# A change to a kernel

A Trainium2 kernel in raw Bass. Each change is traced through the code before it is run; then its result is given, and at the end why.

## The inputs

From the reference program:

~~~python
D_MODEL = 1024
BATCH = 1
SEQ = 512
DEPTH = 2
MIX_WIDTH = D_MODEL
A_HEADS = 4
A_HEAD_DIM = MIX_WIDTH // 2 // A_HEADS
A_WIDTH = A_HEADS * A_HEAD_DIM
B_HEADS = 4
B_HEAD_DIM = MIX_WIDTH // 2 // B_HEADS
B_WIDTH = B_HEADS * B_HEAD_DIM
IN_AB = A_WIDTH + 2 * B_WIDTH
CONV_WIDTH = 31
POOL_WINDOWS = (2, 4, 8, 16)
C_GROUPS = len(POOL_WINDOWS)
C_GROUP_DIM = D_MODEL // C_GROUPS
D_FF = int(math.ceil((8 * D_MODEL / 3) / 256) * 256)
N_EVEN = (DEPTH + 1) // 2
N_ODD = DEPTH // 2
RMS_EPS = 1e-6
LN_EPS = 1e-5
GRID_W = 64
CTX_LEN = 256
N_MIXERS = 2
BLOCK = 128
WINDOW = 128
HEAD_DIM = 64
A_HEADS_2 = D_MODEL // HEAD_DIM
A_KV_HEADS = max(1, A_HEADS_2 // 8)
B_HEADS_2 = D_MODEL // (2 * HEAD_DIM)
D_FF_2 = 4 * D_MODEL
N_MOD = 6
ROPE_BASE = 10000.0
SUBLN_EPS = 1e-5
NEG_INF = -1e30
DEEPNORM_ALPHA = (2 * DEPTH) ** 0.25
DEEPNORM_BETA = (8 * DEPTH) ** -0.25
N_A_LAYERS = (DEPTH + 1) // 2
N_B_LAYERS = DEPTH // 2
_drawn_inputs = setup_inputs
def setup_inputs(seed=0):
    out = dict(first_inputs(seed))
    for name, value in second_inputs(seed + 1).items():
        if name != "x":
            out[name + "_2"] = value
    return out
def setup_inputs(seed=0):
    import zlib
    import numpy as np
    out = dict(_drawn_inputs(seed))
    spreads = {}
    factors = {'conv_b': 3.7,
     'conv_ln_b': 7.282,
     'ctx_2': 3.409,
     'b_ada_2': 3.13,
     'a_wq_2': 5.403,
     'a_wk_2': 5.316,
     'a_sink_2': 8.0,
     'b_lq1_2': 64.0,
     'b_lk1_2': 64.0,
     'b_lq2_2': 8.0,
     'b_lk2_2': 64.0,
     'b_subln_g_2': 8.0}
    for name, (base, spread) in spreads.items():
        noise = np.random.default_rng([zlib.crc32(name.encode()), seed]).standard_normal(out[name].shape)
        drawn = base * np.exp(spread * noise) if base else spread * noise
        out[name] = __import__('jax').numpy.asarray(drawn.astype(out[name].dtype))
    for name, factor in factors.items():
        out[name] = (out[name] * factor).astype(out[name].dtype)
    return out
~~~

## The kernel

This version passes the check below. Parts that the changes do not touch are left out, as marked.

~~~python
import math
from contextlib import ExitStack
import numpy as np
import concourse.bass as bass
import concourse.mybir as mybir
F32 = mybir.dt.float32
F32R = mybir.dt.float32r
BF16 = mybir.dt.bfloat16
ALU = mybir.AluOpType
ACT = mybir.ActivationFunctionType
AX_X = mybir.AxisListType.X
P = 128
D = 1024
KT = D // P
T = 512
C = 256
TT = T + C
BLK = 2048
HALF = BLK // 2
RING = 3
QT = T // P
NTT = TT // P
DH = 64
HEADS_A = 4
# ... lines 25 to 32 stand in the diff
ML_IT = D_FF2 // 256
N_MOD = 6
ADA_PAIRS = N_MOD * D // 512
RMS_EPS = 1e-6
LN_EPS = 1e-5
N_SMALL = 2
ALPHA = 4.0 ** 0.25
LAM_INIT = 0.8 - 0.6 * math.exp(-0.3)
SCALE = DH ** -0.5
NEG = -1e30
# ... lines 43 to 45 left out
Q_TILES = [*range(QT, NTT), *range(QT)]
UNITS = [(e, n, h) for e in range(2) for n in Q_TILES for h in range(4)]
N_UNITS = len(UNITS)
LEAD = 3
# ... lines 50 to 52 left out
X_ONLY = [(0, T)]
X_CTX = [(0, T), (T, C)]
PASSES = {"l1": [(0, 1)], "l2": [(0,), (1,)], "l3": [(0,)], "n5": [(0, 1)]}
B_WIN = 0
B_WOUT = B_WIN + 6
FF_BLOCKS = 5 * FF_IT + 2
B_FF = [B_WOUT + 4, B_WOUT + 4 + FF_BLOCKS + 1]
B_POOL = B_FF[0] + FF_BLOCKS
# ... lines 61 to 71 left out
    for first in B_FF:
        at = b - first
# ... lines 74 to 80 left out
SPLITS = [0]
# ... lines 82 to 96 left out
def build(nc, ins, out):
    ctx = ExitStack()
    with ctx:
# ... lines 100 to 102 left out
        def share(signal, phases):
            before = 0
            for phase, n in phases.items():
                shared[f"{phase}_{signal}"] = (signal, before)
                before += n
        with_ctx = ["l1", "l2"]
        norms = ["n1", "n2", "n3", "n4", "n5", "l1", "l2", "l3", "l4"]
        tiles = {n: KT for n in norms}
        share("sq", tiles)
        share("sum", tiles)
        share("std", {n: 2 if n in with_ctx else 1 for n in norms})
# ... lines 114 to 120 stand in the diff
        share("res", {"n5": KT, "l1": KT, "l2": KT, "l3": KT, "l4": KT})
        for kind, steps in (("ff", FF_IT), ("ml", ML_IT)):
            pair = (kind + "0", kind + "1")
            for signal in ("silu" if kind == "ff" else "relu", "mul", "hi", "h"):
                for n, phase in enumerate(pair):
                    shared[f"{phase}_{signal}"] = (f"{kind}_{signal}", 2 * steps * n)
            for n, phase in enumerate(pair):
                shared[f"{phase}_up"] = (f"{kind}_up", (2 if kind == "ff" else 1) * steps * n)
                shared[f"{phase}_down"] = (f"{kind}_down", (KT - 2) * steps * n)
                shared[f"{phase}_dfree"] = (f"{kind}_dfree", (KT * steps + 8) * n)
        for n in range(2):
            shared[f"ff{n}_ada"] = ("ada", ADA_PAIRS * n)
            shared[f"ff{n}_sel"] = ("ada_sel", ADA_PAIRS * n)
            shared[f"ff{n}_arow"] = ("ada_row", 2 * ADA_PAIRS * n)
        sems = {}
        def sem(name):
            name = shared.get(name, (name, 0))[0]
            if name not in sems:
                sems[name] = ctx.enter_context(nc.semaphore(name))
            return sems[name]
        def when(name, count):
# ... lines 142 to 147 stand in the diff
        Alo = sb("Alo", [P, KT, TT], F32R)
        whi = sb("whi", [P, RING, BLK], F32R)
        raw = sb("raw", [P, RING, BLK])
        wlo = nc.alloc_sbuf_tensor_at("wlo", [P, RING, BLK], F32R, offset=nc.sbuf_base - 4 * RING * BLK)
        tmp = sb("tmp", [P, 4, TT])
        std = sb("std", [P, TT])
        std_r = nc.alloc_sbuf_tensor_at("std_r", [P, TT], F32R, offset=nc.sbuf_base - 4 * TT)
        rstd = sb("rstd", [P, TT])
        rstd_r = nc.alloc_sbuf_tensor_at("rstd_r", [P, TT], F32R, offset=nc.sbuf_base - 4 * TT)
        vec = sb("vec", [P, N_VEC])
        ident = sb("ident", [P, P])
        ones = sb("ones", [P, P])
        epsr = sb("epsr", [P, 3])
# ... lines 161 to 167 left out
        sm = sb("sm", [P, 8, 8])
        hnorm = sb("hnorm", [P, 2, 8 * QT])
        maskb = sb("maskb", [P, 3, P], BF16)
        ARENA = 16128
        arena = sb("arena", [P, ARENA])
        arena_at = nc.sbuf_base - 4 * ARENA
        def carve(at, *shape):
            n = int(np.prod(shape))
            assert at + n <= ARENA, (at, shape)
            a = arena[:, at:at + n]
            if len(shape) == 2:
                a = a.rearrange("p (a b) -> p a b", a=shape[0])
            if len(shape) == 3:
                a = a.rearrange("p (a b c) -> p a b c", a=shape[0], b=shape[1])
            return a, at + n
        hhi = nc.alloc_sbuf_tensor_at("hhi", [P, 3, 2, TT], F32R, offset=arena_at)
        hlo = nc.alloc_sbuf_tensor_at("hlo", [P, 3, 2, TT], F32R, offset=arena_at + 4 * 6 * TT)
        H_END = 12 * TT
        csil, _ = carve(ARENA - KT * ADA_GROUP, KT, ADA_GROUP)
        halves, HALVES_END = carve(H_END, 2, TT)
        dft, at = carve(0, 2, QT, T)
        upad, at = carve(at, 4, UP)
        conv, at = carve(at, 4, T)
        pf, at = carve(at, 4, T)
        zz, at = carve(at, 2, QT * 256)
        csd, at = carve(at, 256)
# ... lines 194 to 205 stand in the diff
        sinq, at = carve(at, T)
        masks, base = carve(at, 2, P)
        swapA = halves[:, :, 0:T]
        vT = tmp[:, 1, :]
        kh, kl = std_r, rstd_r
        probA = [tmp[:, i, 0:641] for i in (2, 3, 0, 1)]
        ptA0, at = carve(O_END, 5, T)
        vcur, at = carve(at, NTT, DH)
        assert at <= H_END
        kd, at = carve(base, 2, TT)
        vA, at = carve(at, NTT, P)
        q01 = nc.alloc_sbuf_tensor_at("q01", [P, 2, TT], F32R, offset=arena_at + 4 * H_END)
        q23 = nc.alloc_sbuf_tensor_at("q23", [P, 2, TT], F32R, offset=arena_at + 4 * at)
        assert at + 2 * TT <= ARENA
        ptA1 = nc.alloc_sbuf_tensor_at("ptA1", [P, 5, T], F32, offset=Ahi_at)
        ptA = [ptA0, ptA1]
        qs = [q23[:, 0, :], q23[:, 1, :], q01[:, 0, :], q01[:, 1, :], *(Ahi[:, 4 + h, :] for h in range(4))]
        rot = tmp[:, 0:2, :]
# ... lines 224 to 226 left out
        aT, at = carve(O_END, NTT, T)
        assert at <= H_END
        vB, at = carve(H_END, NTT, 256)
        assert at == HALVES_END
        q0 = nc.alloc_sbuf_tensor_at("q0", [P, KT, TT], F32R, offset=arena_at)
        at = base - 2 * P
# ... lines 233 to 237 left out
        ps = ctx.enter_context(nc.psum_tensor("ps", [P, 8, 512], F32))
        psf = ps[:, :, :].rearrange("p b n -> p (b n)")
# ... lines 240 to 245 left out
        def v(name, i, n=1):
            a = _cols[name][0] + i
            return vec[:, a:a + n]
# ... lines 249 to 252 left out
        def _(sp):
            def load_small(name, dst):
                sp.dma_start(dst, ins[name]).then_inc(sem("small"), 16)
            def load(b, slot, half):
                sp.dma_start(raw[:, slot, half * HALF:(half + 1) * HALF],
                             ins["stream"][b, :, half * HALF:(half + 1) * HALF]).then_inc(sem(f"raw{slot}{half}"), 16)
            for h in range(2):
                sp.dma_start(X[:, 4 * h:4 * h + 4, 0:T], ins["xT"][:, 4 * h:4 * h + 4, :]).then_inc(sem(f"x{h}"), 16)
            sp.dma_start(vec[:, :], ins["vec"]).then_inc(sem("vec"), 16)
# ... lines 262 to 266 left out
            sp.dma_start(dft.rearrange("p a b c -> p (a b c)"), ins["dft"]).then_inc(sem("dft"), 16)
            sp.dma_start(ident[:, :], ins["ident"]).then_inc(sem("tables"), 16)
            sp.dma_start(X[:, :, T:TT], ins["ctxT"]).then_inc(sem("tables"), 16)
            with sp.Fori(1, N_BLOCKS // RING) as i:
                for s in range(RING):
                    for half in range(2):
                        sp.wait_ge(*when("w_used", 2 * RING * i + (2 * (s - RING) + half + 1)))
                        load(RING * i + s, s, half)
            for b in range(N_BLOCKS // RING * RING, N_BLOCKS):
                for half in range(2):
                    sp.wait_ge(*when("w_used", 2 * (b - RING) + half + 1))
                    load(b, b % RING, half)
            for h in range(2):
                sp.wait_ge(*when("l4_res", 4 * h + 4))
                sp.dma_start(out[:, 4 * h:4 * h + 4, :], X[:, 4 * h:4 * h + 4, 0:T]).then_inc(sem("stored"), 16)
            sp.wait_ge(*when("stored", 32))
        @block.gpsimd
        def _(pool):
            def split(s, half, loaded, nth):
                part = slice(half * HALF, (half + 1) * HALF)
                pool.wait_ge(*when(f"raw{s}{half}", loaded))
                pool.sem_inc(sem("w_turn"), 1)
                pool.tensor_scalar(whi[:, s, part], raw[:, s, part], 1.0, 1.0, ALU.mult, ALU.mult).then_inc(sem("w_hi"), 1)
                pool.wait_ge(*when("w_hi", nth))
                pool.tensor_tensor(wlo[:, s, part], raw[:, s, part], whi[:, s, part], ALU.subtract).then_inc(sem("w_split"), 1)
# ... lines 292 to 294 left out
            def split_run(first, end):
# ... lines 296 to 300 left out
                for b in range(first, a * RING):
                    split_block(b)
                with pool.Fori(0, z - a) as i:
                    for s in range(RING):
                        split_block(a * RING + s, 2 * RING * i, i)
                for b in range(z * RING, end):
                    split_block(b)
            def split_swiglu(f):
                B0 = B_FF[f]
                for b in (B0 + 2, B0 + 3):
                    split_block(b)
                with pool.Fori(0, FF_IT // 3) as p:
                    for s in range(3):
                        for b in (1, 3, 4):
                            split_block(B0 + 4 + 5 * s + b, FF_SPLITS * p, 5 * p)
                for i in range(FF_IT // 3 * 3, FF_IT - 1):
                    for b in (1, 3, 4):
                        split_block(B0 + 4 + 5 * i + b)
# ... lines 319 to 331 stand in the diff
                for u in range(N_UNITS):
                    e, n, h = UNITS[u]
                    pool.wait_ge(*when("denA", N_UNITS * g + u + 1))
                    pool.sem_inc(sem("pool_turn"), 1)
                    prob = probA[u % 4][:, 0:len(keys(n)) * P]
                    pool.tensor_scalar(prob, prob, sm[:, u % 8, 2:3], 1.0, ALU.mult, ALU.mult).then_inc(sem("pA"), 1)
            def norm_residual(name, use, cols):
                width = sum(n for _, n in cols)
                pool.wait_ge(*when(f"{name}_m", len(cols) * KT))
                for i in range(KT + 1):
                    if i < KT:
                        pool.tensor_tensor(X[:, i, 0:width], X[:, i, 0:width], rstd[:, 0:width], ALU.mult).then_inc(sem(f"{name}_y"), 1)
                    if i >= 1:
                        pool.wait_ge(*when(f"{name}_y", i))
                        pool.tensor_scalar(X[:, i - 1, 0:width], X[:, i - 1, 0:width], rg[:, use, i - 1:i], rb[:, use, i - 1:i], ALU.mult,
                                           ALU.add).then_inc(sem(f"{name}_res"), 1)
# ... lines 348 to 355 left out
        def _(pe):
            def product(dst, cols, b, off, rhs, k, kn):
                mm = None
                for w, part in ((whi, 0), (whi, 1), (wlo, 0)):
                    for c, (c0, n) in enumerate(cols):
                        mm = pe.matmul(dst[c], w[:, b % RING, off:off + P], rhs(k, part, c0, n),
                                       start=(k == 0 and w is whi and part == 0), stop=(k == kn - 1 and w is wlo))
                return mm
            def a_rhs(k, part, c0, n):
                return (Ahi, Alo)[part][:, k, c0:c0 + n]
            def h_rhs(slot):
                return lambda k, part, c0, n: (hhi, hlo)[part][:, slot, k, c0:c0 + n]
            def columns(name, blocks, cols, dsts, ready=None):
                for k in range(KT):
                    if ready:
                        pe.wait_ge(*when(ready, k + 1))
                    for n, (ws, at) in enumerate(blocks):
                        if k % 4 == 0:
                            pe.wait_ge(*when("w_split", ws + (k // 4 + 1)))
                        for j in range(2):
# ... lines 376 to 378 left out
                            if j == 1 and k == 3 and n == 0:
                                mm.then_inc(sem("w_used"), 1)
                            if j == 1 and k == KT - 1:
                                mm.then_inc(sem("w_used"), 2 if n else 1)
# ... lines 383 to 391 left out
            def rms(name, bank=0):
                column_sums(f"{name}_sum", bank, X_ONLY, squares, f"{name}_sq")
# ... lines 394 to 402 left out
                mm.then_inc(sem("w_used" if ends_block else name), 2 if ends_block else 1)
            def dense(name, b0, cols, ready, first_two=True):
                slots = 8 // len(cols)
                dst = [[ps[:, (j % slots) * len(cols) + c, 0:n] for c, (_, n) in enumerate(cols)] for j in range(8)]
# ... lines 407 to 415 left out
            win = [(SPLITS[B_WIN + i], B_WIN + i) for i in range(6)]
# ... lines 417 to 439 left out
                mm.then_inc(sem("z_done"), 1)
# ... lines 441 to 448 left out
                mm.then_inc(sem("y_done"), 1)
# ... lines 450 to 452 left out
            for h in range(4):
# ... lines 454 to 456 left out
                pe.matmul(ps[:, h, :], ones[:, :], tmp[:, h, 0:T], start=True, stop=True).then_inc(sem("cvar"), 1)
            pe.wait_ge(*when("cstd", 4))
            dense("wout", B_WOUT, X_ONLY, "mix_out")
            def ada(at, e, rounds=0):
                for half in range(2):
                    pe.wait_ge(*when(f"raw{at % RING}{half}", 16 * rounds + (16 * (at // RING) + 16)))
                    for g in range(4):
                        k = 4 * half + g
                        mm = pe.matmul(ps[ADA_GROUP * g:ADA_GROUP * (g + 1), 6 + e, 0:256], csil[:, k, :],
                                       raw[:, at % RING, k * 256:(k + 1) * 256], start=(half == 0), stop=(half == 1),
                                       skip_group_check=True)
                    mm.then_inc(sem("w_used"), 1)
# ... lines 469 to 474 left out
            def down_job(name, i, ws, at, m, rhs, cols, slots):
                if m % 4 == 0:
                    pe.wait_ge(*when("w_split", ws + (m // 4 + 1)))
                pe.wait_ge(*when(f"{name}_dfree", 8 * i + (m + 9 - slots)))
                dst = [ps[:, 4 + len(cols) * (m % slots) + c, 0:n] for c, (_, n) in enumerate(cols)]
                for k in range(2):
                    mm = product(dst, cols, at, m // 4 * HALF + k * 512 + m % 4 * P, rhs, k, 2)
                mm.then_inc(sem("w_used" if m % 4 == 3 else f"{name}_down"), 1)
            def swiglu(f, name, ready):
                B0 = B_FF[f]
                def up(i, at, more, rounds):
                    for part in range(2):
                        ada(at + 2 * part, part, rounds)
                        pe.wait_ge(*when(f"{name}_silu" if part == 0 else f"{name}_mul", 2 * i))
# ... lines 489 to 503 left out
                with pe.Fori(0, FF_IT // 3) as p:
                    for s in range(3):
                        step(3 * p + s, B0 + 4 + 5 * s, s, FF_SPLITS * p, 5 * p)
                for i in range(FF_IT // 3 * 3, FF_IT - 1):
                    step(i, B0 + 4 + 5 * i, i % 3)
                i = FF_IT - 1
                b = B0 + 4 + 5 * i
                pe.wait_ge(*when(f"{name}_ada", i + 1))
                for e in range(2):
                    ada(b + e, e)
                ada_select(name, i + 2)
                down(i, b + 2, i % 3, 0)
            rms("n2")
# ... lines 517 to 533 stand in the diff
            columns("kvA_done", [(SPLITS[B_KV], B_KV)], X_CTX, [[ps[:, 4, :], ps[:, 5, 0:C]], [ps[:, 6, :], ps[:, 7, 0:C]]], "n5_out")
            pe.wait_ge(*when("w_split", SPLITS[B_KV + 2]))
            for k in range(KT):
                mm = product([ps[:, 0, :], ps[:, 1, 0:C]], X_CTX, B_KV + 1, k * 256, a_rhs, k, KT)
            mm.then_inc(sem("w_used"), 2)
            pe.wait_ge(*when("kvA_evac", 3))
            for t in range(NTT):
                mm = pe.transpose(psf[:, 4 * 512 + t * P:4 * 512 + (t + 1) * P], vT[:, t * P:(t + 1) * P], ident[:, :])
            mm.then_inc(sem("vA_done"), 1)
            pe.wait_ge(*when("vA", 1))
            dense("qA", B_WQA, X_CTX, None)
            def window_scores(u, g, e, h, n):
                q = qs[4 * e + h][:, n * P:(n + 1) * P]
                mid = 2 * (u % 2) * 512 + 512
                first, last = window(n)
                if last > first:
                    a = mid - (last - first) * P
                    ends = [k for k in (first, last - 1) if k != n]
                    for part in (kh, kl):
                        pe.matmul(psf[:, a:mid], q, part[:, first * P:last * P], start=(part is kh), stop=False,
                                  skip_group_check=True)
# ... lines 555 to 590 left out
            with pe.Fori(0, 2) as g:
                pe.wait_ge(*when("ks", g + 1))
                for u in range(N_UNITS + LEAD + 3):
# ... lines 594 to 602 left out
                    four, part = divmod(u - LEAD - 4, 4)
# ... lines 604 to 716 left out
        def _(act):
            def copy(dst, src, scale=1.0):
                return act.activation(dst, src, ACT.Copy, scale=scale)
# ... lines 720 to 728 left out
            def norm_std(name, bank, cols, eps):
                act.wait_ge(*when(f"{name}_sum", KT))
                for c, (c0, n) in enumerate(cols):
                    act.activation(std[:, c0:c0 + n], ps[:, bank + c, 0:n], ACT.Sqrt, scale=1.0 / D,
                                   bias=epsr[:, eps:eps + 1]).then_inc(sem(f"{name}_std"), 1)
# ... lines 734 to 739 left out
            def rms(name, bank, ready, before, split=True):
                norm_squares(name, X, ready, before, 1, T)
                norm_std(name, bank, X_ONLY, 0)
                if split:
                    split_hi(name, normed, f"{name}_y", 1, T)
            def split_hi_modulated(name, use, cols):
                for nth, part in enumerate(PASSES[name]):
                    for k in range(KT):
                        act.wait_ge(*when(f"{name}_m", len(part) * (nth * KT + k + 1)))
                        for c in part:
                            c0, n = cols[c]
                            mm = act.activation(Ahi[:, k, c0:c0 + n], tmp[:, k % 4, c0:c0 + n], ACT.Identity,
                                                bias=s2[:, use, k, c:c + 1])
                        mm.then_inc(sem(f"{name}_hi"), 1)
            def layernorm(name, cols, bank, use):
                width = sum(n for _, n in cols)
# ... lines 756 to 760 left out
                for k in range(KT):
                    act.wait_ge(*when(f"{name}_y", k + 1))
                    act.activation(X[:, k, 0:width], X[:, k, 0:width], ACT.Identity,
                                   bias=v("ln2_b", KT + k)).then_inc(sem(f"{name}_res"), 1)
# ... lines 765 to 775 left out
            for c in range(2):
                copy(csm[:, :, c * P:(c + 1) * P], ps[:, 4 + c, :].rearrange("p (h e) -> p h e", h=HEADS_A)).then_inc(sem("csm"), 1)
            for h in range(HEADS_A):
# ... lines 779 to 783 left out
                copy(pf[:, h, :], ps[:, h, :]).then_inc(sem("pf"), 1)
            def fourier_mid(h):
                act.wait_ge(*when("z_done", h + 1))
                if h >= 2:
                    act.wait_ge(*when("y_done", h - 1))
                zb = (4 + 2 * (h % 2)) * 512
                copy(zz[:, h % 2, :], psf[:, zb:zb + 1024]).then_inc(sem("z"), 1)
            def fourier_out(h):
                act.wait_ge(*when("y_done", h + 1))
                copy(Ahi[:, h, 0:T], ps[:, h, :]).then_inc(sem("mix_hi"), 1)
# ... lines 794 to 802 left out
            for h in range(4):
                act.wait_ge(*when("cd", h + 1))
                act.activation(tmp[:, h, 0:T], conv[:, h, :], ACT.Square).then_inc(sem("csq"), 1)
            for h in range(4):
                act.wait_ge(*when("cvar", h + 1))
                act.activation(pf[:, h, :], ps[:, h, :], ACT.Sqrt, scale=1.0 / P, bias=epsr[:, 1:2]).then_inc(sem("cstd"), 1)
            for h in range(4):
                act.wait_ge(*when("cy", h + 1))
                act.activation(tmp[:, h, 0:T], conv[:, h, :], ACT.Silu, bias=v("conv_ln_b", h)).then_inc(sem("csilu"), 1)
            for h in range(4):
                act.wait_ge(*when("csilu", h + 1))
                copy(Ahi[:, 4 + h, 0:T], tmp[:, h, 0:T]).then_inc(sem("mix_hi"), 1)
            def swiglu(f, name):
                B0 = B_FF[f]
                def rows(b_a, gap):
                    for e in range(2):
                        act.wait_ge(*block_used(b_a + gap * e))
                        copy(arow[:, e, :], ps[:, 6 + e, 0:256]).then_inc(sem(f"{name}_arow"), 1)
                def step(i, b, slot, first):
                    rows(b, 1 if first else 2)
                    for j in range(2):
                        if j:
                            act.wait_ge(*block_used(b + 2 if first else b + 1))
                        else:
                            act.wait_ge(*when(f"{name}_up", 2 * i + 1))
                        if not first:
                            act.wait_ge(*when(f"{name}_mul", 2 * i + j - 1))
                        act.activation(tmp[:, 2 + j, 0:T], ps[:, j, :], ACT.Silu).then_inc(sem(f"{name}_silu"), 1)
                    for j in range(2):
                        act.wait_ge(*when(f"{name}_mul", 2 * i + j + 1))
                        copy(hhi[:, slot, j, 0:T], tmp[:, j, 0:T]).then_inc(sem(f"{name}_hi"), 1)
                step(0, B0, 0, True)
                with act.Fori(0, FF_IT // 3) as p:
                    for s in range(3):
                        step(3 * p + s + 1, 15 * p + (B0 + 4 + 5 * s), (s + 1) % 3, False)
                for i in range(FF_IT // 3 * 3 + 1, FF_IT):
# ... lines 839 to 851 stand in the diff
            swiglu(1, "ff1")
            rms("n5", 0, "ff1_dfree", 8 * FF_IT, split=False)
            split_hi_modulated("n5", 0, X_CTX)
            def swap_halves(swap, slot, src, scale):
                for q in range(4):
                    mm = copy(swap[32 * q:32 * q + 32, slot, :], src[32 * (q ^ 1):32 * (q ^ 1) + 32, :], scale)
                return mm
            act.wait_ge(*when("tables", 16 * 5))
            copy(maskb[:, 0, :], ident[:, :]).then_inc(sem("maskb"), 1)
            copy(maskb[:, 1:3, :], masks).then_inc(sem("maskb"), 1)
            for j in range(2):
# ... lines 863 to 866 left out
                bank = 4 + 2 * j
                copy(kd[:, j, T:TT], ps[:, bank + 1, 0:C])
                swap_halves(swapA, j, ps[:, bank, :], 1.0).then_inc(sem("kvA_swap"), 1)
            act.wait_ge(*block_used(B_KV + 1))
            copy(vT[:, 0:T], ps[:, 0, :])
            copy(vT[:, T:TT], ps[:, 1, 0:C]).then_inc(sem("kvA_evac"), 1)
            for j in range(8):
# ... lines 874 to 877 left out
                bank = 2 * (j % 4)
# ... lines 879 to 883 left out
                swap_halves(swapA, j % 2, ps[:, bank, :], SCALE).then_inc(sem("qA_swap"), 1)
            act.sem_inc(sem("ptA"), 2)
            act.sem_inc(sem("sA_free"), 2)
            with act.Fori(0, 2) as g:
                def take_query(e, h):
                    half = slice(DH * (h % 2), DH * (h % 2) + DH)
                    copy(qs[4 * e + h][half], O[half, bass.ds(4 * g + (2 * e + h // 2), 1), :].rearrange("p a t -> p (a t)")).then_inc(sem("qs_hi"), 1)
                act.wait_ge(*when("kvA_evac", 2))
                copy(kh[:, :], kd[:, bass.ds(g, 1), :].rearrange("p a t -> p (a t)")).then_inc(sem("ks_hi"), 1)
# ... lines 893 to 898 left out
                def take_turned(u):
# ... lines 900 to 907 left out
                    copy(ptA[u // 4 % 2][:, 0:nk, h * P:(h + 1) * P],
                         psf[:, four:four + nk * P].rearrange("p (t q) -> p t q", t=nk)).then_inc(sem("ptA"), 1)
# ... lines 910 to 929 left out
            def mlp(l, name, cols):
                B0 = B_ML[l]
                width = sum(n for _, n in cols)
# ... lines 933 to 1034 left out
        def _(dve):
# ... lines 1036 to 1038 left out
            def norm_rstd(name, n_std, width):
                dve.wait_ge(*when(f"{name}_std", n_std))
                dve.reciprocal(rstd[:, 0:width], std[:, 0:width]).then_inc(sem(f"{name}_rstd"), 1)
                dve.wait_ge(*when(f"{name}_rstd", 1))
            def scaled(name, k, g, dst, width=T):
                return dve.scalar_tensor_tensor(out=dst, in0=X[:, k, 0:width], scalar=v(g[0], g[1] + k),
                                                in1=rstd[:, 0:width], op0=ALU.mult, op1=ALU.mult)
            def rms(name, g):
                norm_rstd(name, 1, T)
                for k in range(KT + 1):
                    if k < KT:
                        scaled(name, k, g, tmp[:, k % 4, 0:T]).then_inc(sem(f"{name}_y"), 1)
                    if k >= 1:
                        split_lo(f"{name}_out", f"{name}_hi", k - 1, tmp[:, (k - 1) % 4, 0:T], T)
# ... lines 1053 to 1057 left out
            def split_lo_modulated(name, nth, k, use, cols):
                dve.wait_ge(*when(f"{name}_hi", nth * KT + k + 1))
                for c in PASSES[name][nth]:
                    c0, n = cols[c]
# ... lines 1062 to 1065 left out
            def layernorm(name, cols, bank, use):
                width = sum(n for _, n in cols)
# ... lines 1068 to 1104 left out
            for first in (0, 2):
# ... lines 1106 to 1121 left out
                for t in pair:
                    last = w + t * TAPS + TAPS - 1
# ... lines 1124 to 1131 left out
            for h in range(4):
                dve.wait_ge(*when("cmu", h + 1))
                dve.scalar_tensor_tensor(out=conv[:, h, :], in0=ps[:, 4 + h, :], scalar=-1.0 / P, in1=conv[:, h, :],
                                         op0=ALU.mult, op1=ALU.add).then_inc(sem("cd"), 1)
            for h in range(4):
                dve.wait_ge(*when("cstd", h + 1))
                dve.reciprocal(pf[:, h, :], pf[:, h, :]).then_inc(sem("crstd"), 1)
                dve.wait_ge(*when("crstd", h + 1))
                dve.wait_ge(*when("cd", h + 1))
                dve.scalar_tensor_tensor(out=conv[:, h, :], in0=conv[:, h, :], scalar=v("conv_ln_g", h), in1=pf[:, h, :],
                                         op0=ALU.mult, op1=ALU.mult).then_inc(sem("cy"), 1)
            for h in range(4):
                split_lo("mix_out", "mix_hi", 4 + h, tmp[:, h, 0:T], T)
            for j in range(8):
# ... lines 1146 to 1149 left out
                dve.tensor_tensor(X[:, j, 0:T], ps[:, j, :], X[:, j, 0:T], ALU.add).then_inc(sem("wout_evac"), 1)
            def swiglu(f, name):
                B0 = B_FF[f]
                dve.sem_inc(sem(f"{name}_dfree"), 8)
                def mods(pair):
                    dve.wait_ge(*when(f"{name}_sel", pair + 1))
                    a = _cols["b_ada"][0] + f * 2 * N_MOD * KT
                    dve.tensor_tensor(modT[:, f, bass.ds(4 * pair, 4), :].rearrange("p k s -> p (k s)"), ps[:, 6, 0:8],
                                      vec[:, bass.ds(8 * pair + a, 8)], ALU.add).then_inc(sem(f"{name}_ada"), 1)
                def hidden(i, b_u, j, first=False):
# ... lines 1160 to 1166 left out
                    dve.tensor_tensor(tmp[:, j, 0:T], ps[:, 2 + j, :], tmp[:, 2 + j, 0:T], ALU.mult).then_inc(sem(f"{name}_mul"), 1)
                def hidden_lo(i, slot, j):
                    dve.wait_ge(*when(f"{name}_hi", 2 * i + j + 1))
                    dve.tensor_tensor(hlo[:, slot, j, 0:T], tmp[:, j, 0:T], hhi[:, slot, j, 0:T],
                                      ALU.subtract).then_inc(sem(f"{name}_h"), 1)
                def add_down(i, b_d, m):
                    if m % 4 == 3:
                        dve.wait_ge(*when("w_used", 2 * b_d + (m // 4 + 1)))
# ... lines 1175 to 1177 left out
                    dve.tensor_tensor(X[:, m, 0:T], ps[:, 4 + m % 2, :], X[:, m, 0:T], ALU.add).then_inc(sem(f"{name}_dfree"), 1)
# ... lines 1179 to 1187 left out
                    hidden(0, B0 + 3, j, True)
                mods(0)
                for j in range(2):
                    hidden_lo(0, 0, j)
                with dve.Fori(0, FF_IT // 3) as p:
                    for s in range(3):
                        step(3 * p + s, 15 * p + (B0 + 4 + 5 * s), (s + 1) % 3)
                for i in range(FF_IT // 3 * 3, FF_IT - 1):
                    step(i, B0 + 4 + 5 * i, (i + 1) % 3)
# ... lines 1197 to 1246 stand in the diff
            dve.wait_ge(*when("ff1_ada", ADA_PAIRS))
            uses = [(0, 0, ("final_g", 0), None), (0, 3, ("ln1_g", 0), ("ln1_b", 0)), (1, 0, ("ln2_g", 0), ("ln2_b", 0)),
                    (1, 3, ("ln1_g", KT), ("ln1_b", KT))]
            for use, (layer, shift, gain, bias) in enumerate(uses):
                sc = modT[:, layer, (shift + 1) * KT:(shift + 2) * KT, :]
                dve.tensor_scalar(s1[:, use, :, :], sc, 1.0, None, ALU.add).then_inc(sem("mods"), 1)
                dve.tensor_scalar(rg[:, use, :], v(*gain, KT), ALPHA, None, ALU.mult).then_inc(sem("mods"), 1)
                if bias:
                    dve.tensor_scalar(rb[:, use, :], v(*bias, KT), ALPHA, None, ALU.mult).then_inc(sem("mods"), 1)
# ... lines 1256 to 1258 left out
            for use, (layer, shift, gain, bias) in enumerate(uses[1:], 1):
                for src in range(2):
                    dve.tensor_tensor(s2[:, use, :, src], s1[:, use, :, src], v(*bias, KT), ALU.mult).then_inc(sem("mods"), 1)
            dve.wait_ge(*when("mods", 18))
            for use, (layer, shift, gain, bias) in enumerate(uses):
                if bias:
                    dve.tensor_tensor(s2[:, use, :, :], s2[:, use, :, :], modT[:, layer, shift * KT:(shift + 1) * KT, :],
                                      ALU.add).then_inc(sem("mods"), 1)
                for src in range(2 if bias else 1):
                    dve.tensor_tensor(s1[:, use, :, src], s1[:, use, :, src], v(*gain, KT), ALU.mult).then_inc(sem("mods"), 1)
            dve.wait_ge(*when("mods", 28))
            dve.wait_ge(*when("tables", 16 * 5))
            norm_rstd("n5", 1, T)
            for k in range(KT + 1):
                if k < KT:
                    modulated("n5", 0, k, 0, 0, 0, T)
                    dve.tensor_scalar(tmp[:, k % 4, T:TT], X[:, k, T:TT], s1[:, 0, k, 1:2], None, ALU.mult).then_inc(sem("n5_m"), 1)
# ... lines 1276 to 1278 left out
            for k in range(KT):
                dve.tensor_scalar(X[:, k, T:TT], X[:, k, T:TT], ALPHA, None, ALU.mult)
                dve.scalar_tensor_tensor(out=X[:, k, 0:T], in0=X[:, k, 0:T], scalar=rg[:, 0, k:k + 1], in1=rstd[:, 0:T],
                                         op0=ALU.mult, op1=ALU.mult).then_inc(sem("n5_res"), 1)
            def rotate(dst, src, scale, half, plain_sem, rot_sem, out_sem):
                dve.scalar_tensor_tensor(out=dst, in0=src, scalar=scale, in1=cosq, op0=ALU.mult,
                                         op1=ALU.mult).then_inc(sem(plain_sem[0]), 1)
                dve.tensor_tensor(half, half, sinq, ALU.mult).then_inc(sem(rot_sem[0]), 1)
                dve.wait_ge(*when(plain_sem[0], plain_sem[1]))
                dve.wait_ge(*when(rot_sem[0], rot_sem[1]))
                dve.tensor_tensor(dst, dst, half, ALU.add).then_inc(sem(out_sem), 1)
# ... lines 1290 to 1295 left out
            dve.tensor_copy(vA.rearrange("p t d -> p (t d)"), psf[:, 4 * 512:4 * 512 + TT]).then_inc(sem("vA"), 1)
# ... lines 1297 to 1303 left out
            with dve.Fori(0, 2) as g:
                def take_query(e, h):
                    half = slice(DH * (h % 2), DH * (h % 2) + DH)
                    other = slice(DH - DH * (h % 2), 2 * DH - DH * (h % 2))
                    dve.wait_ge(*when("qs_hi", 8 * g + (4 * e + h + 1)))
                    dve.tensor_tensor(qs[4 * e + h][other], O[half, bass.ds(4 * g + (2 * e + h // 2), 1), :].rearrange("p a t -> p (a t)"),
                                       qs[4 * e + h][half], ALU.subtract).then_inc(sem("qs"), 1)
# ... lines 1311 to 1324 left out
                for u in range(N_UNITS + LEAD + 4):
# ... lines 1326 to 1339 left out
                    four, part = divmod(u - LEAD - 7, 4)
# ... lines 1341 to 1355 left out
            def mlp(l, name, cols):
                B0 = B_ML[l]
                width = sum(n for _, n in cols)
# ... lines 1359 to 1402 left out
            with dve.Fori(0, 4) as st:
# ... lines 1404 to 1418 left out
                def key_lo(m):
                    dve.wait_ge(*when("qkB_hi", 4 * st + 3 + m))
                    for t in range(2):
                        rows, other = slice(DH * t, DH * t + DH), slice(DH - DH * t, 2 * DH - DH * t)
# ... lines 1423 to 1507 left out
    both = np.stack([np.cos(ang), -np.sin(ang)])
# ... lines 1509 to 1526 left out
def stream(a):
    blocks = []
    win = by_inputs(a["w_in_ab"][0])
# ... lines 1530 to 1573 left out
def kernel(**inputs):
# ... lines 1575 to 1584 left out
    ins = {n: nc.dram_tensor(f"in_{n}", x.shape, F32, kind="ExternalInput").ap() for n, x in arrays.items()}
# ... lines 1586 to 1589 left out
~~~

## The check

Each version is built for the chip and then run in the instruction-level simulator with its race detector on. The run must end, and the outputs must be finite and agree with the reference within bounds. A version can fail by a data race, a semaphore race, a deadlock, NaN or inf, wrong values, a read of memory that it has not written, or a refusal by the build. The simulator fills memory that was never written with NaN and refuses most reads of bytes that still belong to an earlier tile. The race detector takes semaphore waits and drains, with what follows from them, as order. Queue order serves between TensorE's matmuls and transposes, except in the row-tile case below; on another engine it does not order a compute instruction's write after an earlier compute instruction's read, whatever the distance. It also counts as data races, when nothing orders them, two engines on one PSUM bank and 32-partition quadrant, reads included; two matmuls from different row tiles of one tiling mode into one bank and quadrant; and two Pool instructions in which different Q7 cores both read or both write the same 16 partitions, the cores being counted from each operand's start partition. A wait on an engine's compute instruction covers its earlier compute instructions. Most reads of SBUF or PSUM bytes last written under another tensor's name are refused, padding included.

## Change 1, to the kernel above

~~~diff
--- before.py
+++ after.py
@@ -25,8 +25,9 @@
 TAPS = 31
 PADC = TAPS // 2
 UP = T + 2 * PADC
-PADP = 8
-HPAD = T + 2 * PADP
+EDGE = 8
+BANDW = 3 * P
+Z_TAKEN = (0, 2, 6, 4, 1, 3, 5, 7)
 D_FF = 2816
 FF_IT = D_FF // 256
 D_FF2 = 4096
@@ -114,7 +115,7 @@
         share("rstd", {n: 1 for n in norms})
         share("y", {n: KT for n in norms if n not in ("n3", "n5")})
         for signal in ("hi", "out"):
-            share(signal, {n: 2 * KT if n == "l2" else KT for n in norms if n not in ("n3", "l4")})
+            share(signal, {n: 2 * KT if n == "l2" else KT for n in norms if n != "l4"})
         share("m", {"n5": 2 * KT, "l1": 2 * KT, "l2": 2 * KT, "l3": KT})
         share("mu", {n: 1 for n in norms[5:]})
         share("d", {"l1": 2 * KT, "l2": 2 * KT, "l3": KT, "l4": KT})
@@ -142,6 +143,11 @@
             return sem(name), count + shared.get(name, (name, 0))[1]
         def block_used(b):
             return when("w_used", 2 * b + 2)
+        def z_ready(engine, bank):
+            if bank in (4, 7):
+                engine.wait_ge(*when("w_used", 2 * B_POOL + (1 if bank == 4 else 2)))
+            else:
+                engine.wait_ge(*when("z_done", 1 if bank in (0, 2, 6) else 2 if bank in (1, 3) else 3))
         X = sb("X", [P, KT, TT])
         Ahi = sb("Ahi", [P, KT, TT], F32R)
         Ahi_at = nc.sbuf_base - 4 * KT * TT
@@ -194,12 +200,16 @@
         fmap, at = carve(at, 4 * P)
         csm, at = carve(at, 4, 256)
         assert at <= ARENA - KT * ADA_GROUP
-        hp, at = carve(0, KT, HPAD)
-        pa, at = carve(at, 2, HPAD)
-        pb, at = carve(at, 2, HPAD)
-        assert at <= H_END
-        icnt, at = carve(HALVES_END, 4, T)
-        arow, at = carve(at, 2, 256)
+        zhi = nc.alloc_sbuf_tensor_at("zhi", [P, QT, D], F32R, offset=arena_at)
+        zlo = nc.alloc_sbuf_tensor_at("zlo", [P, QT, D], F32R, offset=arena_at + 4 * QT * D)
+        assert 2 * QT * D <= H_END
+        wins, at = carve(HALVES_END, 4, BANDW)
+        eye, at = carve(at, BANDW)
+        assert at <= HALVES_END + 4 * T
+        arow, at = carve(HALVES_END + 4 * T, 2, 256)
+        band = nc.alloc_sbuf_tensor_at("band", [P, 4, BANDW], F32R, offset=arena_at + 4 * at)
+        edge = nc.alloc_sbuf_tensor_at("edge", [P, 4, 2, EDGE], F32R, offset=arena_at + 4 * (at + 4 * BANDW))
+        icnt, at = carve(at + 4 * BANDW + 8 * EDGE, 4, 2 * EDGE)
         assert at <= ARENA - KT * ADA_GROUP
         O, O_END = carve(0, KT, TT)
         cosq, at = carve(HALVES_END, T)
@@ -319,13 +329,42 @@
                 split_block(B0 + FF_BLOCKS - 1)
             def ring_end(b):
                 return -(-b // RING) * RING
+            def band_matrices():
+                pool.wait_ge(*when("y_done", HEADS_A))
+                pool.wait_ge(*when("tables", 32))
+                pool.memset(eye, 0.0).then_inc(sem("eye"), 1)
+                pool.memset(wins, 0.0).then_inc(sem("eye"), 1)
+                pool.tensor_scalar(edge[:, :, :, :].rearrange("p g s c -> p (g s c)"), ident[:, 0:8 * EDGE], 0.0, None,
+                                   ALU.mult).then_inc(sem("eye"), 1)
+                pool.wait_ge(*when("eye", 3))
+                pool.tensor_scalar(eye[:, P:2 * P], ident[:, :], 1.0, None, ALU.mult).then_inc(sem("eye"), 1)
+                for g in range(4):
+                    w = 2 << g
+                    for c in range(EDGE):
+                        for side, missing in ((0, w // 2 - c), (1, c - EDGE + w // 2)):
+                            if missing > 0:
+                                at = c if side == 0 else P - EDGE + c
+                                pool.tensor_scalar(edge[:, g, side, c:c + 1], ident[:, at:at + 1], missing / w, None,
+                                                   ALU.mult).then_inc(sem("edge"), 1)
+                pool.wait_ge(*when("eye", 4))
+                first, last = P - 2 * EDGE, 2 * P + 2 * EDGE
+                for g in range(4):
+                    src = eye if g == 0 else wins[:, g - 1, :]
+                    back, ahead = (1, 0) if g == 0 else (1 << (g - 1), 1 << (g - 1))
+                    if g:
+                        pool.wait_ge(*when("wins", g))
+                    pool.tensor_tensor(wins[:, g, first:last], src[:, first - back:last - back],
+                                       src[:, first + ahead:last + ahead], ALU.add).then_inc(sem("wins"), 1)
+                pool.wait_ge(*when("wins", 4))
+                for g in range(4):
+                    pool.tensor_scalar(wins[:, g, :], wins[:, g, :], 1.0 / (2 << g), None, ALU.mult).then_inc(sem("wins"), 1)
+                for g in range(4):
+                    pool.wait_ge(*when("wins", 4 + g + 1))
+                    pool.tensor_tensor(band[:, g, :], wins[:, g, :], eye, ALU.subtract).then_inc(sem("band"), 1)
             split_run(0, B_FF[0])
+            band_matrices()
             split_swiglu(0)
             split_block(B_POOL)
-            pool.wait_ge(*when("w_split", SPLITS[B_POOL + 1]))
-            for k in range(6):
-                pool.wait_ge(*when("pool_hi", k + 1))
-                pool.tensor_tensor(Alo[:, k, 0:T], tmp[:, k % 4, 0:T], Ahi[:, k, 0:T], ALU.subtract).then_inc(sem("pool_lo"), 1)
             split_swiglu(1)
             split_run(B_KV, ring_end(B_WOA))
             with pool.Fori(0, 2) as g:
@@ -517,17 +556,61 @@
             pe.wait_ge(*when("csil", 2))
             pe.wait_ge(*when("sel", 1))
             swiglu(0, "ff0", "n2_out")
-            rms("n3")
+            def pool_squares(k):
+                pe.wait_ge(*when("n3_sq", k + 1))
+                for t in range(QT):
+                    mm = pe.matmul(ps[:, 7, t:t + 1], tmp[:, k % 4, t * P:(t + 1) * P], ones[:, 0:1],
+                                   start=(k == 0), stop=(k == KT - 1), skip_group_check=True)
+                mm.then_inc(sem("n3_sum"), 1)
+            def pool_features(g, tiles):
+                for t in tiles:
+                    for k in range(2):
+                        for a, w in ((Ahi, whi), (Alo, whi), (Ahi, wlo)):
+                            at = g // 2 * HALF + k * 512 + g % 2 * 256
+                            mm = pe.matmul(psf[:, t * D + g * 256:t * D + (g + 1) * 256], a[:, 2 * g + k, t * P:(t + 1) * P],
+                                           w[:, B_POOL % RING, at:at + 256], start=(k == 0 and a is Ahi and w is whi),
+                                           stop=(k == 1 and w is wlo), skip_group_check=True)
+                return mm
+            def pool_windows(j):
+                g = j // 2
+                for half in range(2):
+                    base = half * 256
+                    ends = [(1, 0, band[:, g, 2 * P:2 * P + EDGE]), (3, 256 - EDGE, edge[:, g, 1, :])]
+                    if half == 0:
+                        ends = [(0, 0, edge[:, g, 0, :]), (2, 256 - EDGE, band[:, g, P - EDGE:P])]
+                    for s, at, n, moving in ((2 * half, 0, 256, band[:, g, P:3 * P]), (2 * half + 1, 0, 256, band[:, g, 0:2 * P]),
+                                             *((s, at, EDGE, moving) for s, at, moving in ends)):
+                        for z in (zhi, zlo):
+                            mm = pe.matmul(ps[:, Z_TAKEN[j], base + at:base + at + n], z[:, s, j * P:(j + 1) * P], moving,
+                                           start=(s == 2 * half and n == 256 and z is zhi),
+                                           stop=(n == EDGE and at > 0 and z is zlo), skip_group_check=True)
+                return mm
+            pe.wait_ge(*when("ff0_ada", ADA_PAIRS))
             for g in range(4):
+                for k in (2 * g, 2 * g + 1):
+                    pool_squares(k)
                 if g % 2 == 0:
                     pe.wait_ge(*when("w_split", SPLITS[B_POOL] + g // 2 + 1))
-                pe.wait_ge(*(when("pool_lo", 2 * g + 2) if g < 3 else when("pool_last", 2)))
-                for m in range(2):
-                    j = 2 * g + m
-                    for k in range(2):
-                        mm = product([ps[:, j, :]], X_ONLY, B_POOL, g // 2 * HALF + k * 512 + g % 2 * 256 + m * P,
-                                     lambda k, part, c0, n: a_rhs(2 * g + k, part, c0, n), k, 2)
-                    mm.then_inc(sem("w_used" if j % 4 == 3 else "pool_done"), 1)
+                pe.wait_ge(*when("n3_out", 2 * g + 2))
+                mm = pool_features(g, (0, 1, 3) if g < 2 else (0, 1))
+                if g % 2:
+                    mm.then_inc(sem("z_done"), 1)
+                if g == 2:
+                    pe.wait_ge(*when("ff0_dfree", 8 * FF_IT + 7))
+                    pool_features(0, (2,))
+                    pool_features(1, (2,)).then_inc(sem("w_used"), 1)
+            pe.wait_ge(*when("ff0_dfree", 8 * FF_IT + 8))
+            pool_features(2, (2,))
+            pool_features(3, (2,)).then_inc(sem("z_done"), 1)
+            pe.wait_ge(*when("n3_std", 1))
+            pool_features(2, (3,))
+            pool_features(3, (3,)).then_inc(sem("w_used"), 1)
+            pe.wait_ge(*when("band", 4))
+            pe.wait_ge(*when("edge", 26))
+            for j in range(KT):
+                if j % 4 == 0:
+                    pe.wait_ge(*when("z_lo", j + 4))
+                pool_windows(j).then_inc(sem("pool_done"), 1)
             rms("n4")
             swiglu(1, "ff1", "n4_out")
             rms("n5")
@@ -839,13 +922,23 @@
                     step(i, B0 + 5 * i - 1, i % 3, False)
                 rows(B0 + 4 + 5 * (FF_IT - 1), 1)
             rms("n2", 0, "wout_evac", 0)
-            act.dma_start(icnt.rearrange("p a b -> p (a b)"), ins["icnt"]).then_inc(sem("icnt"), 16)
+            ends = ins["icnt"].rearrange("p (g s c) -> p g s c", g=4, c=EDGE)
+            for side, s in enumerate((0, T // EDGE - 1)):
+                act.dma_start(icnt[:, :, side * EDGE:(side + 1) * EDGE], ends[:, :, s, :]).then_inc(sem("icnt"), 16)
             swiglu(0, "ff0")
-            rms("n3", 0, "ff0_dfree", 8 * FF_IT, split=False)
             for k in range(KT):
-                act.wait_ge(*when("pool_y", k // 2 + 1))
-                copy(Ahi[:, k, 0:T], tmp[:, k % 4, 0:T]).then_inc(sem("pool_hi"), 1)
-            act.wait_ge(*when("pool_lo", 6))
+                act.wait_ge(*when("ff0_dfree", 8 * FF_IT + k + 1))
+                copy(Ahi[:, k, 0:T], X[:, k, 0:T], v("mix_g", KT + k)).then_inc(sem("n3_hi"), 1)
+                if k >= 4:
+                    act.wait_ge(*when("n3_sum", k - 3))
+                act.activation(tmp[:, k % 4, 0:T], X[:, k, 0:T], ACT.Square).then_inc(sem("n3_sq"), 1)
+            act.wait_ge(*when("n3_sum", KT))
+            act.activation(sm[:, 0, 0:QT], ps[:, 7, 0:QT], ACT.Sqrt, scale=1.0 / D, bias=epsr[:, 0:1]).then_inc(sem("n3_std"), 1)
+            act.wait_ge(*when("n3_rstd", 1))
+            for bank in Z_TAKEN:
+                z_ready(act, bank)
+                copy(zhi[:, bank // 2, bank % 2 * 512:bank % 2 * 512 + 512], ps[:, bank, :],
+                     sm[:, 1, bank // 2:bank // 2 + 1]).then_inc(sem("z_hi"), 1)
             rms("n4", 0, "pool_evac", 0)
             for name, dst in (("cosq", cosq), ("sinq", sinq), ("masks", masks.rearrange("p a k -> p (a k)"))):
                 act.dma_start(dst, ins[name]).then_inc(sem("tables"), 16)
@@ -1197,50 +1290,38 @@
                 mods(FF_IT)
                 for m in range(KT):
                     add_down(FF_IT - 1, B0 + FF_BLOCKS - 1, m)
+                    if f == 0 and m >= 2:
+                        pool_lo(m - 2)
+            def pool_lo(k):
+                dve.wait_ge(*when("n3_hi", k + 1))
+                dve.scalar_tensor_tensor(out=Alo[:, k, 0:T], in0=X[:, k, 0:T], scalar=v("mix_g", KT + k), in1=Ahi[:, k, 0:T],
+                                         op0=ALU.mult, op1=ALU.subtract).then_inc(sem("n3_out"), 1)
             rms("n2", ("ffn_g", 0))
             swiglu(0, "ff0")
-            for a in (0, PADP + T):
-                dve.memset(hp[:, :, a:a + PADP], 0.0).then_inc(sem("hp"), 1)
-            norm_rstd("n3", 1, T)
-            dve.wait_ge(*when("icnt", 16))
-            n_win = 0
-            for g in range(4):
-                for k in (2 * g, 2 * g + 1):
-                    scaled("n3", k, ("mix_g", KT), hp[:, k, PADP:PADP + T]).then_inc(sem("hp"), 1)
-                dve.wait_ge(*when("hp", 2 + 2 * g + 2))
-                if g:
-                    dve.wait_ge(*when("pool_y", g))
-                src, width = hp[:, 2 * g:2 * g + 2, :], HPAD
-                for d in range(g + 1):
-                    dst = (pa, pb)[d % 2]
-                    width -= 1 << d
-                    if d:
-                        dve.wait_ge(*when("win", n_win))
-                    dve.tensor_tensor(dst[:, :, 0:width], src[:, :, 0:width], src[:, :, 1 << d:(1 << d) + width],
-                                      ALU.add).then_inc(sem("win"), 1)
-                    n_win += 1
-                    src = dst
-                start = PADP - (1 << g)
-                other = (pb, pa)[g % 2]
-                dve.wait_ge(*when("win", n_win))
-                for m in range(2):
-                    dve.tensor_tensor(other[:, m, 0:T], src[:, m, start:start + T], icnt[:, g, :], ALU.mult).then_inc(sem("win"), 1)
-                n_win += 2
-                dve.wait_ge(*when("win", n_win))
-                if g >= 2:
-                    dve.wait_ge(*when("pool_lo", 2 * g - 2))
-                dve.tensor_tensor(tmp[:, 2 * (g % 2):2 * (g % 2) + 2, 0:T], other[:, :, 0:T],
-                                  hp[:, 2 * g:2 * g + 2, PADP:PADP + T], ALU.subtract).then_inc(sem("pool_y"), 1)
             for k in (6, 7):
-                dve.wait_ge(*when("pool_hi", k + 1))
-                dve.tensor_tensor(Alo[:, k, 0:T], tmp[:, k % 4, 0:T], Ahi[:, k, 0:T], ALU.subtract).then_inc(sem("pool_last"), 1)
-            for j in range(8):
-                if j % 4 == 3:
-                    dve.wait_ge(*when("w_used", 2 * B_POOL + j // 4 + 1))
-                else:
-                    dve.wait_ge(*when("pool_done", j - j // 4 + 1))
-                dve.scalar_tensor_tensor(out=X[:, j, 0:T], in0=ps[:, j, :], scalar=v("pool_scale", j), in1=X[:, j, 0:T],
-                                         op0=ALU.mult, op1=ALU.add).then_inc(sem("pool_evac"), 1)
+                pool_lo(k)
+            dve.wait_ge(*when("n3_std", 1))
+            dve.reciprocal(sm[:, 1, 0:QT], sm[:, 0, 0:QT]).then_inc(sem("n3_rstd"), 1)
+            dve.wait_ge(*when("n3_rstd", 1))
+            for n, bank in enumerate(Z_TAKEN):
+                at = bank % 2 * 512
+                dve.wait_ge(*when("z_hi", n + 1))
+                dve.scalar_tensor_tensor(out=zlo[:, bank // 2, at:at + 512], in0=ps[:, bank, :], scalar=sm[:, 1, bank // 2:bank // 2 + 1],
+                                         in1=zhi[:, bank // 2, at:at + 512], op0=ALU.mult, op1=ALU.subtract).then_inc(sem("z_lo"), 1)
+            dve.wait_ge(*when("icnt", 32))
+            for n in range(KT + 1):
+                if n < KT:
+                    g = n // 2
+                    dve.wait_ge(*when("pool_done", n + 1))
+                    ends = ps[:, Z_TAKEN[n], :].rearrange("p (s c) -> p s c", c=EDGE)[:, 0:T // EDGE:T // EDGE - 1, :]
+                    dve.scalar_tensor_tensor(out=ends, in0=ends, scalar=float(2 << g),
+                                             in1=icnt[:, g, :].rearrange("p (s c) -> p s c", s=2),
+                                             op0=ALU.mult, op1=ALU.mult).then_inc(sem("pool_ends"), 1)
+                if n:
+                    j = n - 1
+                    dve.wait_ge(*when("pool_ends", n))
+                    dve.scalar_tensor_tensor(out=X[:, j, 0:T], in0=ps[:, Z_TAKEN[j], :], scalar=v("pool_scale", j), in1=X[:, j, 0:T],
+                                             op0=ALU.mult, op1=ALU.add).then_inc(sem("pool_evac"), 1)
             rms("n4", ("ffn_g", KT))
             swiglu(1, "ff1")
             dve.wait_ge(*when("ff0_ada", ADA_PAIRS))
~~~

### Trace

1. Hunks in order.
- Constants: `EDGE`, `BANDW = 384`, `Z_TAKEN`; `HPAD` goes.
- `share`: n3 gets 8 counts in `hi` and `out`.
- `z_ready`: maps banks to `w_used` or `z_done`.
- Arena: `hp/pa/pb` become `zhi/zlo`; new `wins`, `eye`, `band`, `edge`, small `icnt`; `arow` stays.
- Pool: new `band_matrices`; the Alo work is removed.
- PE: `pool_squares` (bank 7), `pool_features`, `pool_windows`.
- ACT: two icnt DMAs, Ahi copies, squares, sqrt into `sm`, zhi copies.
- DVE: `pool_lo`, reciprocal in `sm`, zlo, edge scaling, evacuation.

2. Arena. zhi is words 0..4096 and zlo 4096..8192, under H_END = 9216. HALVES_END = 10752. wins takes 1536 and eye 384, ending at 12672, under 12800. arow runs 12800..13312, band to 14848, edge to 14912, icnt to 14976. With four ada groups over 128 partitions, ADA_GROUP is 32 and the limit is 15872. It fits.

3. Do Pool's early writes hit live mixer data? From the printed carves, pf ends at 10360, zz at 12408, csd at 12664, fmap at 13176 and csm at 14200. The new tensors overlap zz, csd, fmap and csm. `pool.wait_ge(*when("y_done", HEADS_A))` follows the last Fourier matmul, and a wait covers earlier PE work. upad, conv and pf lie below 10752. `tables` at 32 needs both ident and ctxT, because the later table DMAs come only after `pool_evac`.

4. Band values. eye is 1 at column P+p. For g=0, `src[col-1] + src[col]` puts ones at p and p+1. For g=1, shifts of -1 and +1 give p-1..p+2. For g=3 the support is p-7..p+8, inside 112..272. Edge increments are 1+3+7+15 = 26, which matches `when("edge", 26)`. The `eye` counts 3 and 4 and the `wins` counts 4 and 8 agree, and each Pool read after write has a wait. The in-place scaling of wins follows `when("wins", 4)`, so its earlier readers are finished. The edge algebra also holds: sum/w - x + x*missing/w, times w*icnt, gives sum*icnt - x.

5. Counts of n3. ACT increments n3_hi, n3_sq eight times each and n3_std once; PE increments n3_sum eight times; DVE increments n3_out eight times and n3_rstd once. The shared offsets then place n4 correctly. No `y` is produced for n3, and `share("y", …)` already excludes it.

6. Can the new interleaving hang? DVE after add_down(5) runs pool_lo(3), needing n3_hi 4, which ACT gives before any n3_sum wait. After add_down(6), pool_lo(4) needs n3_hi 5, and the k=4 copy precedes ACT's wait for n3_sum 1. After add_down(7), pool_lo(5) needs n3_hi 6, hence n3_sum 1; PE has issued its last down job and passed `ff0_ada` 12 by then. At g=0 PE needs n3_out 2, at g=2 n3_out 6, at g=3 n3_out 8; all are reachable. No cycle appears.

7. Bank reuse. Squares go to bank 7 after `when("ff0_ada", ADA_PAIRS)`; the ada rows of banks 6 and 7 were consumed before that. Banks 0 to 3 were read by silu and mul before dfree 89, which ACT awaited before n3_sq 1. Bank 4 is last read by add_down(6), matched by `8 * FF_IT + 7`; bank 5 by m=7, matched by `+ 8`. `pool_features(3, (3,))` writes bank 7 after n3_std 1, so the ACT read is over.

8. z publication. Tiles 0, 1, 3 of g=0,1 fill banks 0, 2, 6 and are signalled by z_done 1. Bank 4 is covered by w_used 2*B_POOL+1, banks 1 and 3 by z_done 2, bank 5 by z_done 3, bank 7 by w_used +2. The two w_used increments also come after every read of their weight half. DVE reads a bank after `z_hi` n+1, when ACT is on another. Windows j=0..3 need the even banks, which are the first four of Z_TAKEN, and z_lo 4 covers them; j=4 waits for 8.

9. Written-bits of the big groups. In pool_features, g=0 at columns 0..255 is complete before g=1 starts at 256 in the same bank, so clearing does no harm. In pool_windows, only the first matmul of each half starts; half 0 is finished before half 1 clears the bank. The 8-column additions fall on columns already set.

10. Written-bits of `pool_squares`. Are its four column groups closed before the next starts? The loop is `for t in range(QT)` with `start=(k == 0)`, and output `ps[:, 7, t:t + 1]`.
- k=0: t=0 starts, setting column 0. t=1 starts, clearing the whole bank's bits and setting column 1. t=2 and t=3 do the same. Afterwards only column 3 has its bit.
- k=1: t=0 has start false and a clear bit, so it overwrites column 0 and sets the bit. Columns 1 and 2 do likewise. Column 3 adds.
- k=4 and k=7: all four bits are set, so all add.
The Trainium skill's PSUM page states this: first_mm clears bits over the full 2 KiB bank on the written quadrants, and an open group's next matmul overwrites its sum. All outputs span 128 partitions, so no quadrant separates them. `skip_group_check=True` leaves no complaint.

11. Consequence. Columns 0, 1, 2 hold the squares of channels 128..1023 only; column 3 holds all. ACT computes `ACT.Sqrt, scale=1.0 / D` of these, giving a std about 6% low for tokens 0..383 on evenly spread channels. The reciprocal in `sm[:, 1, …]` scales zhi and zlo, so the pool branch is about 7% too large there. It stays finite and enters X through `pool_scale`. The value of pool_scale is not printed, but a kernel with hi/lo splits suggests tight bounds.

12. Other places. X*g is rounded into Ahi and the remainder into Alo, matching the token-wise rstd applied later. tmp slots are reused only after `n3_sum` k-3. `ends` selects s=0 and s=63, a legal fp32 PSUM operand with icnt in SBUF. cosq overwrites wins only after pool_evac, downstream of the `band` wait. hhi in ff1 overwrites zhi after all windows are read.

13. Weighing. No race, hang or unwritten read was found in the printed lines. The start flag of `pool_squares` drops the k=0 contribution for three token tiles on every schedule. The forecast is a run that ends with finite but wrong outputs; the remaining doubt is how small pool_scale makes the error.

Verdict before the run: it gives wrong values (chance of passing: 9 in 100).

### Result

The version failed with a data race.

~~~text
PsumBankConflict: PSUM bank conflict (core 0): Activation READ(ps) and the earlier PE WRITE(ps) both use PSUM bank 1, partitions 0-31, and nothing orders them: the earlier instruction is PE instruction #2476 and engine Activation is only synchronized with PE instructions through #2470.
Prior Instruction I-3188 :  PE Matmult out=[dt.float32@ps_set+768:[[4096, 128], [1, 256]]] in=[dt.float32r@wlo_49_set+3840:[[6144, 128], [1, 256]], dt.float32r@Ahi_set+5376:[[6144, 128], [1, 128]]] start_tensor_calc=False stop_tensor_calc=True tile_size=(128, 128) tile_position=(0, 0) 
Current Instruction I-9276 : ACT Activation wait:S[z_done]>=2 out=[dt.float32r@zhi_54_set+512:[[4096, 128], [1, 512]]] in=[dt.float32@ps_set+512:[[4096, 128], [1, 512]], 0, dt.float32@sm_set+8:[[64, 128], [1, 1]], 0] func=ActivationFunctionType.Copy  update:S[z_hi]++1
~~~

## Trying a fix

Activation waits for `z_done` at 2 and reads bank 1. PE #2476 is the write at `ps` + 768 with `Ahi` + 5376: group 3, tile 0, the sixth matmul after `pool_squares(7)`, which ends at #2470. Only `n3_sum`, through `n3_rstd`, orders ACT. The mixer already uses `z_done`: `fourier_mid` waits for h + 1, so four heads leave it at 4, and the new waits in `z_ready` for 1, 2 and 3 are already met. The increments are placed rightly; the waits must start at `HEADS_A`. That also mends banks 0, 2, 6, 3 and 5 and needs no new semaphore. Separately, step 10 holds: each `start` in `pool_squares` clears the bank's bits, losing k = 0 for three columns. Only t = 0 may start.

~~~diff
--- before.py
+++ after.py
@@ -148,5 +148,5 @@
                 engine.wait_ge(*when("w_used", 2 * B_POOL + (1 if bank == 4 else 2)))
             else:
-                engine.wait_ge(*when("z_done", 1 if bank in (0, 2, 6) else 2 if bank in (1, 3) else 3))
+                engine.wait_ge(*when("z_done", HEADS_A + (1 if bank in (0, 2, 6) else 2 if bank in (1, 3) else 3)))
         X = sb("X", [P, KT, TT])
         Ahi = sb("Ahi", [P, KT, TT], F32R)
@@ -561,5 +561,5 @@
                 for t in range(QT):
                     mm = pe.matmul(ps[:, 7, t:t + 1], tmp[:, k % 4, t * P:(t + 1) * P], ones[:, 0:1],
-                                   start=(k == 0), stop=(k == KT - 1), skip_group_check=True)
+                                   start=(k == 0 and t == 0), stop=(k == KT - 1), skip_group_check=True)
                 mm.then_inc(sem("n3_sum"), 1)
             def pool_features(g, tiles):
~~~

Counts 5, 6 and 7 can be reached only by the three pool increments, so each bank read follows its last matmul. At k = 0 the first column clears the bits and the other three overwrite; later steps add. The Fourier total of four is likely, since the loop that raises it is in left-out lines; a larger total would leave the race, a smaller one would hang. A further fault behind the race also remains possible, but the counts, banks and carves recounted agree. Chance of passing: 85 in 100.

The patched version passed the check.

The pass bears out waits counted from `HEADS_A`: a smaller Fourier total would hang, and a larger one would leave bank 1 unordered. The loop that raises it stands in left-out lines. The patch removes both faults. Not run on a chip, and no run tested the `start` hunk alone. "That also mends banks 0, 2, 6" is too wide: `act.wait_ge(*when("n3_sum", KT))` already covered these. That wait is ACT's own, so "through `n3_rstd`" is not needed.

## Why change 1 failed

One name is one running count: `sem(name)` returns the existing semaphore, and no printed `shared` entry offsets `z_done`. A wait proves only that the total was reached, whoever raised it. Before the change, in the printed lines, the name served the mixer alone. On a chip, by the Trainium skill's PSUM page, a TensorE write beside a ScalarE read on one bank and quadrant raises `PSUM_COLLISION`, and ACT could read unfinished sums. The `start` rule is that page's too: while groups on different columns are open in one bank and quadrant, only the first matmul there may clear, and the other groups' first matmuls overwrite on clear bits.

The trace in hindsight. Step 8 went wrong. It says "banks 1 and 3 by z_done 2, bank 5 by z_done 3", as if the semaphore began at zero. Step 5 recounted only the n3 signals and left this one out. Step 13's "No race" falls with step 8.

Steps 10 and 11 found a separate fault, real by the PSUM page. The run stopped at the race, so the wrong values were never seen in a run.

To carry over. When a change adds increments or waits on a named semaphore, search the whole kernel for that name and add up its earlier increments, with any `shared` offset, before accepting a wait count.
